# A change to a kernel

A Trainium2 kernel in Tile. Each change is traced through the code before it is run; then its result is given, and at the end why.

## The inputs

From the reference program:

~~~python
D_MODEL = 1024
BATCH = 1
SEQ = 512
DEPTH = 2
MLSTM_HEADS = 4
MLSTM_DH = 64
MLSTM_CHUNK = 64
CONV_K = 4
HGRN_HEADS = 4
HGRN_DK = 64
HGRN_DV = 64
HGRN_CHUNK = 32
SWA_Q_HEADS = 8
SWA_KV_HEADS = 2
SWA_DH = 64
WINDOW = 128
ROPE_THETA = 500000.0
ROT_DIM = SWA_DH // 4
D_FF = 4 * D_MODEL
PLE_DIM = 256
EPS = 1e-6
MLSTM_W = MLSTM_HEADS * MLSTM_DH
HGRN_KW = HGRN_HEADS * HGRN_DK
HGRN_VW = HGRN_HEADS * HGRN_DV
SWA_QW = SWA_Q_HEADS * SWA_DH
SWA_KVW = SWA_KV_HEADS * SWA_DH
MIX_W = MLSTM_W + HGRN_VW + SWA_QW
IN_SPLITS = (MLSTM_W, MLSTM_W, MLSTM_W, MLSTM_W, MLSTM_HEADS, MLSTM_HEADS,
             HGRN_KW, HGRN_KW, HGRN_VW, HGRN_VW, SWA_QW, SWA_KVW, SWA_KVW)
IN_W = 4 * MLSTM_W + 2 * MLSTM_HEADS + 2 * HGRN_KW + 2 * HGRN_VW + SWA_QW + 2 * SWA_KVW
HEAD_DIM = 64
MIX_WIDTH = D_MODEL
A_HEADS = 4
DIFF_QK_DIM = HEAD_DIM // 2
DIFF_V_DIM = HEAD_DIM
B_HEADS = 6
C_HEADS = 6
DILATED_PATTERNS = ((128, 1), (512, 4), (2048, 16))
Q_BLOCK = 128
D_FF_2 = 2816
def setup_inputs(seed=0):
    out = dict(first_inputs(seed))
    for name, value in second_inputs(seed + 1).items():
        if name != "x":
            out[name + "_2"] = value
    return out
def setup_inputs(seed=0):
    import zlib
    import numpy as np
    out = dict(_drawn_inputs(seed))
    spreads = {}
    factors = {'mlstm_conv_b': 6.907,
     'mlstm_norm_g': 3.499,
     'hgrn_lb_logits': 8.0,
     'hgrn_norm_g': 3.157,
     'swa_q_norm_g': 8.0,
     'swa_k_norm_g': 8.0,
     'swa_sinks': 5.84,
     'ple_norm_g': 7.245,
     'ple_post_norm_g': 2.716,
     'b_mod_2': 4.057,
     'g_attn_2': 8.0,
     'diff_lambda_2': 8.0,
     'subln_g_2': 36.64,
     'forget_bias_2': 30.765,
     'g_mlp_2': 8.0,
     'conv_b_2': 8.0,
     'g_final_2': 8.308}
    for name, (base, spread) in spreads.items():
        noise = np.random.default_rng([zlib.crc32(name.encode()), seed]).standard_normal(out[name].shape)
        drawn = base * np.exp(spread * noise) if base else spread * noise
        out[name] = jnp.asarray(drawn.astype(out[name].dtype))
    for name, factor in factors.items():
        out[name] = (out[name] * factor).astype(out[name].dtype)
    return out
~~~

## The kernel

This version passes the check below. Parts that the changes do not touch are left out, as marked.

~~~python
import math
from contextlib import ExitStack
import numpy as np
import concourse.bass as bass
import concourse.tile as tile
from concourse import mybir
F32 = mybir.dt.float32
F32R = mybir.dt.float32r
BF16 = mybir.dt.bfloat16
I32 = mybir.dt.int32
AF = mybir.ActivationFunctionType
ALU = mybir.AluOpType
AX = mybir.AxisListType
PSUM = bass.MemoryType.PSUM
DRAM = bass.MemoryType.DRAM
P = 128
S = 512
NT = S // P
D = 1024
NF = D // P
DEPTH = 2
EPS = 1e-6
SUB_EPS = 1e-5
BIG = -1.0e30
HSLOT = 1056
FULL = (slice(0, S),)
HALVES = (slice(0, S // 2), slice(S // 2, S))
N_TOK1 = (256, 256, 256, 264, 256, 256, 256)
O_SWA, O_MV, O_HI, O_MO, O_HG = 0, 768, 1032, 1288, 1544
NB1 = sum(N_TOK1)
ROW1G = 256 + 256 + 64 + 64 + 8
SWA_ORDER = (0, 4, 1, 5, 2, 6, 3, 7)
N_TOK2 = (192,) * 6 + (196, 194) + (256, 256, 256)
ROW2 = 128 + 64
DFF2 = 2816
NF2 = DFF2 // P
CH2 = (6, 6, 5, 5)
def _rows(ap, shape):
    return ap.broadcast_to(shape)
class Builder:
    def __init__(self, ctx, tc, d, out, cfg=None):
        self.tc, self.nc, self.d, self.out = tc, tc.nc, d, out
        self.cfg = cfg or {}
        nc = self.nc
        pool = lambda n, **k: ctx.enter_context(tc.tile_pool(name=n, bufs=1, **k))
        self.cp, self.gp, self.wp = pool("cp"), pool("gp"), pool("wp")
        self.pp, self.dp = pool("pp", space=PSUM), pool("dp", space=DRAM)
        cp = self.cp
        self.sets = ("A", "B")
        self.x = []
        for i in range(NF):
            t = cp.tile([P, S], F32, name=f"x{i}")
            nc.sync.dma_start(t, d["xT"][:, i * S:(i + 1) * S])
            self.x.append(t)
        self.ident = cp.tile([P, P], F32, name="ident")
        nc.gpsimd.dma_start(self.ident, d["c_ident"])
        self.ones = cp.tile([P, P], F32, name="ones")
        nc.vector.memset(self.ones, 1.0)
        self.mod = [cp.tile([P, 48], F32, name=f"mod{l}") for l in range(DEPTH)]
    def pool(self, name):
        return self.tc.tile_pool(name=name, bufs=1, reuse_waits="tile")
    def slot(self, which, dt=F32):
        return self.gp.tile([P, S], dt, name="slot" + which, tag=which, bufs=16)
    def tmp(self, pool):
        return pool.tile([P, S], F32, name="tmp", tag="tmp", bufs=4)
    def ps(self, tag, shape=(P, S), name=None):
        bufs = {"mm": 2, "S": 2, "T": 2, "o": 2}[tag]
        return self.pp.tile(list(shape), F32, name=name or "ps_" + tag, tag="ps_" + tag, bufs=bufs)
    def rsqrt(self, pool, out, src, scale, eps, n, name, part=P):
        nc = self.nc
        v = pool.tile([P, n], F32, name=name + "_v", tag="rs_v%d" % n, bufs=2)[:part]
        t = pool.tile([P, n], F32, name=name + "_t", tag="rs_t%d" % n, bufs=2)[:part]
        nc.vector.tensor_scalar(v, src, scale, eps, ALU.mult, ALU.add)
        oi = out.bitcast(I32)
        nc.vector.tensor_scalar(oi, v.bitcast(I32), 1, None, ALU.arith_shift_right)
        nc.vector.tensor_scalar(oi, oi, -1, 0x5F3759DF, ALU.mult, ALU.add)
        for _ in range(3):
            nc.vector.tensor_tensor(t, out, out, ALU.mult)
            nc.vector.scalar_tensor_tensor(t, t, -0.5, v, ALU.mult, ALU.mult)
            nc.vector.scalar_tensor_tensor(out, t, 1.5, out, ALU.add, ALU.mult)
    def split(self, hi, lo, src, eng=None):
        nc = self.nc
        nc.scalar.copy(hi, src)
        nc.vector.tensor_tensor(lo, src, hi.bitcast(F32), ALU.subtract)
    def wload(self, name, idx, n):
        nc, wp = self.nc, self.wp
        hs = []
        with self.tc.high_priority():
            for j in range(2):
                raw = wp.tile([P, HSLOT], F32, name="wr", tag="wr", bufs=3)[:, :n // 2]
                nc.sync.dma_start(raw, self.d[name][idx][:, j * n // 2:(j + 1) * n // 2])
                hi = wp.tile([P, HSLOT], F32R, name="wh", tag="wh", bufs=4)[:, :n // 2]
                lo = wp.tile([P, HSLOT], F32R, name="wl", tag="wl", bufs=4)[:, :n // 2]
                self.split(hi, lo, raw)
                hs.append((hi, lo))
        return hs
    def mm3(self, out, prs):
        nc = self.nc
        n = len(prs)
        for i, (ah, al, bh, bl) in enumerate(prs):
            nc.tensor.matmul(out, ah, bh, start=i == 0, stop=False)
            nc.tensor.matmul(out, ah, bl, start=False, stop=False)
            nc.tensor.matmul(out, al, bh, start=False, stop=i == n - 1)
    def feat_group(self, w, kt, ng, act, sink, m0=0, parts=FULL):
        for sl in parts:
            for m in range(ng):
                wh, wl = w[m // (ng // 2)]
                o = (m % (ng // 2)) * kt * P
                pt = self.ps("mm")[:, :sl.stop - sl.start]
                self.mm3(pt, [(wh[:, o + k * P:o + k * P + P], wl[:, o + k * P:o + k * P + P],
                               act[k][0][:, sl], act[k][1][:, sl]) for k in range(kt)])
                sink(m0 + m, pt, sl)
    def tok_group(self, w, kt, c, act, sink):
        for t in range(NT):
            pt = self.ps("mm")[:, :c]
            tt = slice(t * P, t * P + P)
            prs = []
            for k in range(kt):
                wh, wl = w[k // (kt // 2)]
                o = (k % (kt // 2)) * c
                prs.append((act[k][0][:, tt], act[k][1][:, tt], wh[:, o:o + c], wl[:, o:o + c]))
            self.mm3(pt, prs)
            sink(t, pt)
    def norm_stats(self, pool, xs, n, eps, name, parts=FULL, tag="n_R"):
        nc = self.nc
        acc = pool.tile([P, S], F32, name=name + "_acc", tag="n_acc", bufs=1)
        R = pool.tile([P, S], F32, name=name + "_R", tag=tag, bufs=1)
        rt = pool.tile([P, NT], F32, name=name + "_rt", tag="n_rt", bufs=2)
        for sl in parts:
            ts = range(sl.start // P, sl.stop // P)
            w = sl.stop - sl.start
            for i, x in enumerate(xs):
                if i == 0:
                    nc.scalar.activation(acc[:, sl], x[:, sl], AF.Square)
                    continue
                sq = self.tmp(pool)
                nc.scalar.activation(sq[:, sl], x[:, sl], AF.Square)
                if i < len(xs) - 1:
                    nc.vector.tensor_tensor(acc[:, sl], sq[:, sl], acc[:, sl], ALU.add)
            pt = self.ps("o")
            for t in ts:
                tt = slice(t * P, t * P + P)
                nc.tensor.matmul(pt[:, t:t + 1], acc[:, tt], self.ones[:, 0:1], start=True, stop=False)
                nc.tensor.matmul(pt[:, t:t + 1], sq[:, tt], self.ones[:, 0:1], start=False, stop=True)
            self.rsqrt(pool, rt[:, ts[0]:ts[-1] + 1], pt[:, ts[0]:ts[-1] + 1], 1.0 / n, eps, len(ts), name)
            dg = self.tmp(pool)
            for t in ts:
                nc.vector.tensor_scalar(dg[:, t * P:t * P + P], self.ident, rt[:, t:t + 1], None, ALU.mult)
            pr = self.ps("o")
            nc.tensor.matmul(pr[:, :w], self.ones, dg[:, sl], start=True, stop=True)
            nc.scalar.copy(R[:, sl], pr[:, :w])
        return R, rt
    def load_vec(self, pool, name, idx, shape, tag, bufs=1, dt=F32, bc=None, eng=None):
        t = pool.tile(shape, dt, name=tag, tag=tag, bufs=bufs)
        src = self.d[name] if idx is None else self.d[name][idx]
        if bc:
            src = src.partition_broadcast(bc)
        (eng or self.nc.gpsimd).dma_start(t, src)
        return t
    def hsplit(self, which, g):
        nc = self.nc
        act = []
        for i in range(NF):
            h, l = self.slot(which, F32R), self.slot(which, F32R)
            nc.scalar.activation(h, self.x[i], AF.Copy, scale=g[:, i:i + 1])
            nc.vector.scalar_tensor_tensor(l, self.x[i], g[:, i:i + 1], h.bitcast(F32), ALU.mult, ALU.subtract)
            act.append((h, l))
        return act
    def block1_consts(self, pool):
        nc, d = self.nc, self.d
        self.c_swam = self.load_vec(pool, "c_swam", None, [P, 256], "c_swam")
        self.c_lvl = self.load_vec(pool, "c_lvl", None, [P, 7 * 64], "c_lvl", dt=I32)
    def rope1(self, pool):
        nc = self.nc
        pos = pool.tile([P, NT], I32, name="pos")
        nc.gpsimd.dma_start(pos, self.d["posT"])
        inv = pool.tile([P, 8], F32, name="inv")
        nc.gpsimd.dma_start(inv, self.d["c_inv"].partition_broadcast(P))
        pf = pool.tile([P, NT], F32, name="pf")
        nc.vector.tensor_copy(pf, pos)
        ang = pool.tile([P, NT, 8], F32, name="ang")
        for t in range(NT):
            nc.vector.tensor_scalar(ang[:, t, :], inv, pf[:, t:t + 1], None, ALU.mult)
        ang2 = ang.rearrange("p t f -> p (t f)")
        k = pool.tile([P, NT * 8], F32, name="rk")
        r = pool.tile([P, NT * 8], F32, name="rr")
        magic = 1.5 * 2.0 ** 23
        nc.vector.tensor_scalar(k, ang2, 1.0 / (2 * math.pi), None, ALU.mult)
        nc.vector.tensor_scalar(k, k, magic, None, ALU.add)
        nc.vector.tensor_scalar(k, k, -magic, None, ALU.add)
        tp = 2 * math.pi
        c1 = 6.28125
        c2 = float(np.float32(np.round((tp - c1) * 2 ** 19) / 2 ** 19))
        c3 = float(np.float32(tp - c1 - c2))
        nc.vector.scalar_tensor_tensor(r, k, -c1, ang2, ALU.mult, ALU.add)
        nc.vector.scalar_tensor_tensor(r, k, -c2, r, ALU.mult, ALU.add)
        nc.vector.scalar_tensor_tensor(r, k, -c3, r, ALU.mult, ALU.add)
        lim = float(np.nextafter(np.float32(math.pi), np.float32(0)))
        rc = pool.tile([P, NT * 8], F32, name="rc")
        gt = pool.tile([P, NT * 8], F32, name="rg")
        nc.vector.tensor_scalar(rc, r, math.pi / 2, None, ALU.add)
        nc.vector.tensor_scalar(gt, rc, math.pi, None, ALU.is_gt)
        nc.vector.scalar_tensor_tensor(rc, gt, -tp, rc, ALU.mult, ALU.add)
        nc.vector.tensor_scalar(r, r, lim, -lim, ALU.min, ALU.max)
        nc.vector.tensor_scalar(rc, rc, lim, -lim, ALU.min, ALU.max)
        self.cc = pool.tile([P, NT, 16], F32, name="cc")
        self.ss = pool.tile([P, NT, 16], F32, name="ss")
        r3 = r.rearrange("p (t f) -> p t f", f=8)
        c3_ = rc.rearrange("p (t f) -> p t f", f=8)
        nc.scalar.activation(self.cc[:, :, 0:8], c3_, AF.Sin)
        nc.scalar.activation(self.ss[:, :, 8:16], r3, AF.Sin)
        nc.vector.tensor_copy(self.cc[:, :, 8:16], self.cc[:, :, 0:8])
        nc.vector.tensor_scalar(self.ss[:, :, 0:8], self.ss[:, :, 8:16], -1.0, None, ALU.mult)
    def block1_layer(self, l):
        with self.pool(f"b1m{l}") as mp:
            self.mixers1(l, mp)
        if self.cfg.get("stop") == ("mix1", l):
            return
        with self.pool(f"b1f{l}") as fp:
            self.mlp1(l, fp)
        self.sets = self.sets[::-1]
    def mixers1(self, l, mp):
        nc = self.nc
        X, Y = self.sets
        vec = self.load_vec(mp, "vec1", l, [P, 32], "vec1", eng=nc.scalar)
        fv = self.load_vec(mp, "feat1", l, [P, 28], "feat1")
        fb = self.load_vec(mp, "fbias1", l, [4, 1], "fbias1")
        act = self.hsplit(X, vec[:, 0:8])
        R, rt = self.norm_stats(mp, self.x, D, EPS, "n1")
        row = self.load_vec(mp, "row1g", l, [P, ROW1G], "row1g", bc=P)
        def bias(off, n):
            t = mp.tile([P, 264], F32, name="brow", tag="brow", bufs=2)[:, :n]
            nc.gpsimd.dma_start(t, self.d["row1"][l, off:off + n].partition_broadcast(P))
            return t
        def tok_sink(off, n, dst):
            b = bias(off, n)
            return lambda t, pt: nc.vector.scalar_tensor_tensor(dst(t), pt, rt[:, t:t + 1], b, ALU.mult, ALU.add)
        yf = {}
        def feat_sink(base):
            def sink(m, pt, sl):
                j = base + m
                if j < 4:
                    t = self.slot(Y)
                    y = t
                else:
                    t = mp.tile([P, S + 4], F32, name=f"yf{j}")
                    y = t[:, 4:S + 4]
                nc.vector.tensor_tensor(y, pt, R, ALU.mult)
                nc.scalar.activation(y, y, AF.Identity, bias=fv[:, j:j + 1])
                yf[j] = t
            return sink
        def feat(g):
            self.feat_group(self.wload("w_f1", l * 4 + g, 8 * 256), 8, 2, act, feat_sink(2 * g))
        ysw = [mp.tile([P, 768], F32, name=f"ysw{t}") for t in range(NT)]
        for g in range(3):
            w = self.wload("w_t1", l * 3 + g, 8 * 256)
            self.tok_group(w, 8, 256, act, tok_sink(g * 256, 256, lambda t, g=g: ysw[t][:, g * 256:g * 256 + 256]))
        if l == 0:
            self.rope1(self.c1)
        with self.pool(f"sw{l}") as sp:
            self.swa(l, mp, sp, ysw, row)
        feat(0)
        feat(1)
        yhi = [mp.tile([P, 256], F32, name=f"yhi{t}") for t in range(NT)]
        w = self.wload("w_hi1", l, 8 * 256)
        self.tok_group(w, 8, 256, act, tok_sink(O_HI, 256, lambda t: yhi[t]))
        hg = self.hgrn(l, mp, yf, yhi)
        next(hg)
        gm = [mp.tile([P, 256], F32, name=f"gm{t}") for t in range(NT)]
        gg = [mp.tile([P, 256], F32, name=f"gg{t}") for t in range(NT)]
        yv = [mp.tile([P, 4, 66], F32, name=f"yv{t}") for t in range(NT)]
        yg = [mp.tile([P, 8], F32, name=f"yg{t}") for t in range(NT)]
        w = self.wload("w_mv1", l, 8 * 264)
        bmv = bias(O_MV, 264)
        def mv_sink(t, pt):
            h3 = lambda ap: ap.rearrange("p (h e) -> p h e", e=64)
            nc.vector.scalar_tensor_tensor(yv[t][:, :, 0:64], h3(pt[:, 0:256]), rt[:, t:t + 1], h3(bmv[:, 0:256]),
                                           ALU.mult, ALU.add)
            nc.gpsimd.memset(yv[t][:, :, 64:66], 1.0)
            nc.vector.scalar_tensor_tensor(yg[t], pt[:, 256:264], rt[:, t:t + 1], bmv[:, 256:264], ALU.mult, ALU.add)
        self.tok_group(w, 8, 264, act, mv_sink)
        feat(2)
        feat(3)
        ctx = ExitStack()
        sp = ctx.enter_context(self.pool(f"ml{l}"))
        ml = self.mlstm(l, mp, sp, yf, yv, yg, fv, fb)
        next(ml)
        for _ in range(9):
            next(hg)
        for _ in range(4):
            next(ml)
        gh = row[:, 0:512]
        nc.vector.tensor_scalar(gh, gh, 0.5, None, ALU.mult)
        for name, off, dst, silu in (("w_hg1", O_HG, gg, True), ("w_mo1", O_MO, gm, False)):
            w = self.wload(name, l, 8 * 256)
            b = bias(off, 256)
            def gate_sink(t, pt, b=b, dst=dst, silu=silu):
                z = dst[t]
                nc.vector.scalar_tensor_tensor(z, pt, rt[:, t:t + 1], b, ALU.mult, ALU.add)
                th = self.tmp(mp)[:, 0:256]
                nc.scalar.activation(th, z, AF.Tanh, scale=0.5)
                if silu:
                    nc.vector.scalar_tensor_tensor(th, th, 1.0, z, ALU.add, ALU.mult)
                    nc.vector.tensor_tensor(z, th, gh[:, 256:512], ALU.mult)
                else:
                    nc.vector.scalar_tensor_tensor(z, th, 1.0, gh[:, 0:256], ALU.add, ALU.mult)
# ... lines 307 to 321 left out
    def to_feat(self, which, src, tag="T"):
        nc = self.nc
        pt = self.ps(tag)
        for t in range(NT):
            nc.tensor.transpose(pt[:, t * P:t * P + P], src[t], self.ident)
        h, lo = self.slot(which, F32R), self.slot(which, F32R)
        self.split(h, lo, pt)
        return h, lo
    def swa(self, l, mp, sp, ysw, row):
        nc, tc = self.nc, self.tc
        o = 512
        gq, gk, sinks = row[:, o:o + 64], row[:, o + 64:o + 128], row[:, o + 128:o + 136]
        gqk = sp.tile([P, 64], F32, name="gqk")
        nc.vector.tensor_tensor(gqk, gq, gk, ALU.mult)
        nc.vector.tensor_copy(gqk[:, 0:16], gk[:, 0:16])
        ssq = sp.tile([P, NT * 10], F32, name="sw_ssq")
# ... lines 338 to 343 left out
        rr = sp.tile([P, NT * 10], F32, name="sw_r")
        self.rsqrt(sp, rr, ssq, 1.0 / 64, EPS, NT * 10, "sw")
        rq8 = sp.tile([P, NT * 10], F32, name="sw_r8")
        nc.vector.tensor_scalar(rq8, rr, 0.125, None, ALU.mult)
        for t in range(NT):
# ... lines 349 to 355 left out
            a = sp.tile([P, 10, 16], F32, name="sw_a", tag="sw_a", bufs=2)
            b = sp.tile([P, 10, 16], F32, name="sw_b", tag="sw_b", bufs=2)
# ... lines 358 to 363 left out
        for f in range(5):
            pt = self.ps("T")
            for t in range(NT):
                nc.tensor.transpose(pt[:, t * P:t * P + P], ysw[t][:, f * P:f * P + P], self.ident)
# ... lines 368 to 370 left out
        for t in range(NT):
# ... lines 372 to 375 left out
            mx = sp.tile([P, 8], F32, name="sw_mx", tag="sw_mx", bufs=2)
            es = sp.tile([P, 8], F32, name="sw_es", tag="sw_es", bufs=2)
            den = sp.tile([P, 8], F32, name="sw_den", tag="sw_den", bufs=2)
            r8 = rq8[:, t * 10:t * 10 + 8]
            po = self.ps("o")
            for j in range(8):
                f, b, c1 = j // 2, (j % 2) * 64, slice(j, j + 1)
                pt = self.ps("S")[:, :w]
                nc.tensor.matmul(pt, qs[f][b:b + 64, tt], qs[4][b:b + 64, k0:k0 + w], start=True, stop=True)
                s = sp.tile([P, 256], F32, name="sw_s", tag="sw_s", bufs=4)[:, :w]
# ... lines 386 to 389 left out
                if j % 2 == 0:
                    tp = self.ps("T")
                for c in range(w // P):
                    o = (j % 2) * w + c * P
                    nc.tensor.transpose(tp[:, o:o + P], s[:, c * P:c * P + P], self.ident)
                if j % 2 == 1:
                    pT = sp.tile([P, S], F32, name="sw_pT", tag="sw_pT", bufs=2)
# ... lines 397 to 409 left out
    def hgrn(self, l, mp, yf, yhi):
        nc = self.nc
        X, Y = self.sets
        sp = mp
        if l > 0:
            lg = self.load_vec(sp, "lb1", None, [P, 4], "lb1")
            lt = sp.tile([P, 16], F32, name="lb_t")
# ... lines 417 to 430 left out
        one = sp.tile([P, 1], F32, name="hg_one")
        nc.vector.memset(one, 1.0)
        q_, k_, G_, qG, kt_, eE = [], [], [], [], [], []
        for i in range(2):
# ... lines 435 to 439 left out
            G = self.slot(Y)
# ... lines 441 to 458 left out
            ee = sp.tile([P, NT], F32, name=f"hg_ee{i}")
# ... lines 460 to 467 left out
            nc.vector.tensor_tensor(dk, dk, k[:, 0:3 * P], ALU.mult)
            pt = self.ps("T")
            for c in range(3):
                nc.tensor.transpose(pt[:, c * P:c * P + P], dk[:, c * P:c * P + P], self.ident)
            kt = sp.tile([P, 3 * P], F32, name=f"hg_kt{i}")
            nc.scalar.copy(kt, pt[:, 0:3 * P])
            q_.append(q); k_.append(k); G_.append(G); qG.append(qg); kt_.append(kt); eE.append(ee)
        st = [[None] + [sp.tile([P, P], F32, name=f"hg_st{i}{c}") for c in range(3)] for i in range(2)]
        for c in range(3):
            for i in range(2):
                nc.gpsimd.memset(st[i][c + 1], 0.0)
                pu = self.ps("o")
                nc.tensor.matmul(pu[:, 0:P], kt_[i][:, c * P:c * P + P], yhi[c][:, i * P:i * P + P],
                                 start=True, stop=True)
                for b in (0, 64):
# ... lines 483 to 485 left out
                    else:
                        nc.vector.scalar_tensor_tensor(new, st[i][c][b:b + 64, b:b + 64], eE[i][b:b + 64, c:c + 1], u,
                                                       ALU.mult, ALU.add)
        yield
        A = [self.slot(Y) for h in range(4)]
        Dg = [self.slot(Y) for hh in range(2)]
# ... lines 492 to 496 left out
        for lev in range(8):
# ... lines 498 to 520 left out
            for hh in range(2):
                b = hh * 64
                pt = self.ps("S")
                for i in range(2):
                    kk, qq = ops[i]
# ... lines 526 to 538 left out
                else:
                    nc.vector.copy_predicated(Dg[hh].rearrange("p (c t) -> p c t", t=64),
                                              lv[:, lev - 1:lev, :].broadcast_to([P, 8, 64]),
                                              pt.rearrange("p (c t) -> p c t", t=64))
            yield
        for hh in range(2):
            for i in range(2):
# ... lines 546 to 548 left out
                nc.scalar.copy(a3[64:128, :, 64:128], d3[64:128])
        yield
        oS = [self.slot(Y) for _ in range(2)]
        for c in range(NT):
            cs = slice(c * P, c * P + P)
            po = self.ps("o")
            for i in range(2):
                if c > 0:
# ... lines 557 to 562 left out
        ssq = sp.tile([P, 16], F32, name="hg_ssq")
# ... lines 564 to 567 left out
        r = sp.tile([P, 16], F32, name="hg_r")
        self.rsqrt(sp, r, ssq, 1.0 / 64, EPS, 16, "hg")
        self.hgo = oS, r
    def hgrn_out(self, gg):
        oS, r = self.hgo
        for t in range(NT):
            for h in range(4):
                g, o = gg[t][:, h * 64:h * 64 + 64], (t % 2) * 256 + h * 64
                self.nc.vector.scalar_tensor_tensor(g, oS[t // 2][:, o:o + 64], r[:, t * 4 + h:t * 4 + h + 1], g,
                                                    ALU.mult, ALU.mult)
    def mlstm(self, l, mp, sp, yf, yv, yg, fv, fb):
        nc = self.nc
        X, Y = self.sets
        pi, pf = self.ps("T"), self.ps("T")
        for t in range(NT):
            tt = slice(t * P, t * P + P)
            nc.tensor.transpose(pi[0:4, tt], yg[t][:, 0:4], self.ident)
            nc.tensor.transpose(pf[0:4, tt], yg[t][:, 4:8], self.ident)
        one = sp.tile([4, 1], F32, name="ml_one")
        nc.vector.memset(one, 1.0)
        f, e = [sp.tile([P, S], F32, name="ml_W", tag="ml_W", bufs=2)[0:4, :] for _ in range(2)]
        a, M = [sp.tile([P, S], F32, name=n, tag=n, bufs=1)[0:4, :] for n in ("ml_P0", "ml_Md")]
# ... lines 590 to 601 left out
        md = self.dp.tile([1, 4 * S], F32, name=f"ml_md{l}")
        nc.gpsimd.dma_start(md.rearrange("o (h s) -> (o h) s", h=4), M)
        pc = self.ps("T")
        for t in range(NT):
            tt = slice(t * P, t * P + P)
            nc.tensor.transpose(pc[:, t * 4:t * 4 + 4], a[:, tt], self.ident[0:4, 0:4])
            nc.tensor.transpose(pc[:, 16 + t * 4:20 + t * 4], nm[:, tt], self.ident[0:4, 0:4])
        ac = sp.tile([P, 32], F32, name="ml_ac")
        nc.vector.tensor_copy(ac, pc[:, 0:32])
        guard = sp.tile([P, 16], F32, name="ml_gd")
        nc.scalar.activation(guard, ac[:, 16:32], AF.Exp)
        cw, cb = fv[:, 8:24], fv[:, 24:28]
        cw2 = sp.tile([P, 16], F32, name="ml_cw")
        cb2 = sp.tile([P, 4], F32, name="ml_cb")
# ... lines 616 to 620 left out
        for i in (0, 2, 1, 3):
            y = yf[4 + i]
            nc.vector.memset(y[:, 0:4], 0.0)
            z = sp.tile([P, S], F32, name="ml_W", tag="ml_W", bufs=2)
# ... lines 625 to 628 left out
            th = sp.tile([P, S], F32, name="ml_W", tag="ml_W", bufs=2)
# ... lines 630 to 634 left out
        nS = sp.tile([P, NT, 4, 66], F32, name="ml_nS")
        self.mlo = nS, guard
        yield
        for h in range(4):
            b = (h % 2) * 64
# ... lines 640 to 643 left out
            Md = sp.tile([P, NT, P], F32, name="ml_Md", tag="ml_Md", bufs=1)
            nc.gpsimd.affine_select(Md, Mb.rearrange("p (c t) -> p c t", t=P), [[0, NT], [1, P]], ALU.is_ge, 1.0e30,
                                    base=0, channel_multiplier=-1)
            for j in range(NT):
                w = S - j * P
                js = slice(j * P, j * P + P)
                pt = self.ps("T")[:, :w]
                nc.tensor.matmul(pt, k[b:b + 64, js], q[b:b + 64, j * P:S], start=True, stop=True)
                W = sp.tile([P, S], F32, name="ml_W", tag="ml_W", bufs=2)[:, :w]
# ... lines 653 to 656 left out
                Pj = sp.tile([P, w], F32, name=f"ml_P{j}", tag=f"ml_P{j}", bufs=1)
                nc.vector.tensor_tensor(Pj, pt, W, ALU.mult)
                Ps.append(Pj)
            po = self.ps("T")
            for t in range(NT):
                for j in range(t + 1):
                    nc.tensor.matmul(po[:, t * 66:t * 66 + 66], Ps[j][:, (t - j) * P:(t - j) * P + P], yv[j][:, h, :],
                                     start=j == 0, stop=j == t)
            nc.scalar.copy(nS[:, :, h, :], po[:, 0:264].rearrange("p (t e) -> p t e", e=66))
            yield
    def mlstm_out(self, mp, sp, gm):
        nc = self.nc
        nS, guard = self.mlo
        num = nS.rearrange("p t h e -> p (t h) e")
        r = sp.tile([P, 16], F32, name="ml_r")
# ... lines 672 to 674 left out
        ssq = sp.tile([P, 16], F32, name="ml_ssq")
# ... lines 676 to 681 left out
        rs = sp.tile([P, 16], F32, name="ml_rs")
# ... lines 683 to 689 left out
    def mlp1(self, l, fp):
        nc, d = self.nc, self.d
        X, Y = self.sets
        vec = self.load_vec(fp, "vec1", l, [P, 32], "vec1")
        act = self.hsplit(Y, vec[:, 8:16])
        R, _ = self.norm_stats(fp, self.x, D, EPS, "n2")
# ... lines 696 to 698 left out
        def up(c):
            out = []
            def sink(m, pt, sl):
                r = self.tmp(fp)
                nc.scalar.activation(r, pt, AF.Relu)
                nc.vector.tensor_tensor(r, r, r, ALU.mult)
                h = fp.tile([P, S], F32R, name="m_h", tag="m_h", bufs=8)
                lo = fp.tile([P, S], F32R, name="m_l", tag="m_l", bufs=8)
                self.split(h, lo, r)
                out.append((h, lo))
            for g in range(2):
                self.feat_group(self.wload("w_up1", l * 16 + c * 2 + g, 8 * 256), 8, 2, act, sink)
            acts[c] = out
        self.silu_c(fp)
        yt = lambda: fp.tile([P, S], F32, name="yacc", tag="yacc", bufs=NF)
        yacc = [yt() for m in range(NF)]
        def down(c):
            def sink(m, pt, sl):
                if c == 0:
                    nc.scalar.copy(yacc[m], pt)
                else:
                    nc.vector.tensor_tensor(yacc[m], yacc[m], pt, ALU.add)
                if c == 7:
                    nc.vector.tensor_tensor(yacc[m], yacc[m], R2, ALU.mult)
                    nc.vector.tensor_tensor(self.x[m], self.x[m], yacc[m], ALU.add)
            for g in range(2):
                self.feat_group(self.wload("w_dn1", l * 16 + c * 2 + g, 4 * 512), 4, 4, acts[c], sink, 4 * g)
        up(0)
        for c in range(1, 8):
            up(c)
            self.mod_part(l, fp, (c - 1) * 6, c * 6)
            down(c - 1)
        pe = []
        for k in range(2):
            raw = self.tmp(fp)
            nc.gpsimd.dma_start(raw, d["pT"][l][:, k * S:k * S + S])
            h = fp.tile([P, S], F32R, name="p_h", tag="m_h", bufs=8)
            lo = fp.tile([P, S], F32R, name="p_l", tag="m_l", bufs=8)
            self.split(h, lo, raw)
            pe.append((h, lo))
        self.mod_part(l, fp, 42, 48)
        down(7)
        act = self.hsplit(X, vec[:, 16:24])
        ee = [yt() for m in range(NF)]
        self.feat_group(self.wload("w_pp1", l, 2 * 1024), 2, 8, pe, lambda m, pt, sl: nc.scalar.copy(ee[m], pt))
        R, _ = self.norm_stats(fp, self.x, D, EPS, "n3")
        def gsink(m, pt, sl):
            z = self.tmp(fp)[:, sl]
            nc.vector.tensor_tensor(z, pt, R[:, sl], ALU.mult)
            nc.scalar.activation(z, z, AF.Tanh, scale=0.5)
            nc.vector.scalar_tensor_tensor(ee[m][:, sl], z, 1.0, ee[m][:, sl], ALU.add, ALU.mult)
            nc.vector.tensor_tensor(self.x[m][:, sl], self.x[m][:, sl], ee[m][:, sl], ALU.add)
        Re, _ = self.norm_stats(fp, ee, D, EPS, "ne", tag="n_Re")
        gh = fp.tile([P, 8], F32, name="gpost_h")
        nc.vector.tensor_scalar(gh, vec[:, 24:32], 0.5, None, ALU.mult)
        for m in range(NF):
            nc.vector.scalar_tensor_tensor(ee[m], ee[m], gh[:, m:m + 1], Re, ALU.mult, ALU.mult)
        for g in range(4):
            self.feat_group(self.wload("w_pg1", l * 4 + g, 8 * 256), 8, 2, act, gsink, 2 * g,
                            HALVES if l == DEPTH - 1 and g == 3 else FULL)
    def silu_c(self, pool):
        nc = self.nc
        self.sc = self.load_vec(pool, "c_row", None, [P, D], "sc", bc=P)
        th = pool.tile([P, D], F32, name="sc_th", tag="wm", bufs=2)
        nc.scalar.activation(th, self.sc, AF.Tanh, scale=0.5)
        nc.vector.scalar_tensor_tensor(self.sc, th, 1.0, self.sc, ALU.add, ALU.mult)
        nc.vector.tensor_scalar(self.sc, self.sc, 0.5, None, ALU.mult)
    def mod_part(self, l, pool, j0, j1):
        nc = self.nc
        for j in range(j0, j1):
            w = pool.tile([P, D], F32, name="wm", tag="wm", bufs=2)
            nc.sync.dma_start(w, self.d["w_mod"][l][:, j * D:j * D + D])
            nc.vector.tensor_tensor_reduce(w, w, self.sc, 1.0, 0.0, ALU.mult, ALU.add, accum_out=self.mod[l][:, j:j + 1])
    def block2_consts(self, pool):
        nc = self.nc
        lv = lambda n, w: self.load_vec(pool, n, None, [P, w], n)
        self.c_caus = lv("c_caus", S)
        self.c_dil = lv("c_dil", S)
        self.ra = lv("c_ropea", NT * 64)
        self.rb = lv("c_ropeb", NT * 128)
        self.identb = pool.tile([P, P], BF16, name="identb")
        nc.scalar.copy(self.identb, self.ident)
        self.trib = pool.tile([P, P], BF16, name="trib")
        nc.scalar.copy(self.trib, self.c_caus[:, 3 * P:])
    def norm_mod(self, pool, which, g, shift, name):
        nc = self.nc
        act = [(self.slot(which, F32R), self.slot(which, F32R)) for _ in range(NF)]
        for sl in HALVES:
            R, _ = self.norm_stats(pool, self.x, D, EPS, name, (sl,))
            for i in range(NF):
                h, l = act[i][0][:, sl], act[i][1][:, sl]
                t = self.tmp(pool)[:, sl]
                nc.vector.scalar_tensor_tensor(t, self.x[i][:, sl], g[:, i:i + 1], R[:, sl], ALU.mult, ALU.mult)
                nc.scalar.activation(h, t, AF.Identity, bias=shift[:, i:i + 1])
                nc.vector.scalar_tensor_tensor(l, t, shift[:, i:i + 1], h.bitcast(F32), ALU.add, ALU.subtract)
        return act
    def block2_layer(self, l):
        nc = self.nc
        with self.pool(f"b2m{l}") as mp:
            vec = self.load_vec(mp, "vec2", l, [P, 64], "vec2")
            mod = self.mod[l]
            nc.vector.tensor_tensor(mod, mod, vec[:, 16:64], ALU.add)
            nc.vector.scalar_tensor_tensor(mod[:, 8:16], mod[:, 8:16], 1.0, vec[:, 0:8], ALU.add, ALU.mult)
            nc.vector.scalar_tensor_tensor(mod[:, 32:40], mod[:, 32:40], 1.0, vec[:, 8:16], ALU.add, ALU.mult)
            nc.vector.tensor_scalar(mod[:, 40:48], mod[:, 40:48], 0.5, None, ALU.mult)
            self.mixers2(l, mp)
        if self.cfg.get("stop") == ("mix2", l):
            return
        with self.pool(f"b2f{l}") as fp:
            self.mlp2(l, fp)
    def rope_group(self, mp, pt, t, tab, half, nh):
        nc = self.nc
        w = nh * 2 * half
        a = mp.tile([P, 256], F32, name="rp_a", tag="rp_a", bufs=6)[:, :w]
        b = mp.tile([P, 256], F32, name="rp_b", tag="rp_b", bufs=2)[:, :w]
        hv = lambda ap: ap.rearrange("p (h e) -> p h e", e=2 * half)
        base = t * 4 * half
        bc = lambda lo, hi: tab[:, base + lo:base + hi].unsqueeze(1).broadcast_to([P, nh, hi - lo])
        p3, a3, b3 = hv(pt), hv(a), hv(b)
        nc.vector.tensor_tensor(a3, p3, bc(0, 2 * half), ALU.mult)
        nc.vector.tensor_tensor(b3[:, :, 0:half], p3[:, :, half:], bc(2 * half, 3 * half), ALU.mult)
        nc.vector.tensor_tensor(b3[:, :, half:], p3[:, :, 0:half], bc(3 * half, 4 * half), ALU.mult)
        nc.gpsimd.tensor_tensor(a, a, b, ALU.add)
        return a
    def rope_proj(self, mp, w, act, tab, half, dst):
        nc = self.nc
        a = {}
        def sink(t, pt):
            a[t] = self.rope_group(mp, pt, t, tab, half, 128 // half)
        self.tok_group(w, 8, 256, act, sink)
        for f in range(2):
            tp = self.ps("mm")
            for t in range(NT):
                nc.tensor.transpose(tp[:, t * P:t * P + P], a[t][:, f * P:f * P + P], self.ident)
            nc.scalar.copy(dst[f], tp)
    def softmax_block(self, mp, q, k, t, in1, scale, tri=False, row=None):
        nc = self.nc
        w = (t + 1) * P
        pt = self.ps("S")[:, :w]
        nc.tensor.matmul(pt, q[:, t * P:w], k[:, 0:w], start=True, stop=not tri,
                         tile_position=None if row is None else (row, 0))
        if tri:
            nc.tensor.matmul(pt[:, t * P:w], self.identb, self.trib, start=False, stop=True)
        s = mp.tile([P, S], F32, name="at_s", tag="at_s", bufs=5)[:, :w]
        st = mp.tile([P, 2], F32, name="at_st", tag="at_st", bufs=8)
        nc.vector.tensor_tensor_reduce(s, pt, in1, 1.0, -3.0e38, ALU.add, ALU.max, accum_out=st[:, 0:1])
        nc.vector.tensor_scalar(st[:, 0:1], st[:, 0:1], -scale, None, ALU.mult)
        nc.scalar.activation(s, s, AF.Exp, bias=st[:, 0:1], scale=scale, accum_out=st[:, 1:2])
        return s, st[:, 1:2]
    def pv(self, mp, s, t, po, v):
        nc = self.nc
        w = (t + 1) * P
        tp = self.ps("T")
        for c in range(t + 1):
            nc.tensor.transpose(tp[:, c * P:c * P + P], s[:, c * P:c * P + P], self.ident)
        pT = mp.tile([P, S], F32, name="at_pT", tag="at_pT", bufs=3)[:, :w]
        nc.scalar.copy(pT, tp[:, :w])
        for c in range(t + 1):
            nc.tensor.matmul(po, pT[:, c * P:c * P + P], v(c), start=c == 0, stop=c == t)
    def mixers2(self, l, mp):
        nc = self.nc
        X, Y = self.sets
        mod = self.mod[l]
        lam_init = 0.8 - 0.6 * math.exp(-0.3 * l)
        row = self.load_vec(mp, "row2", l, [P, ROW2], "row2", bc=P)
        fb = self.load_vec(mp, "fbias2", l, [6, 1], "fbias2")
        act = self.norm_mod(mp, X, mod[:, 8:16], mod[:, 0:8], "n4")
        qk = [self.slot(Y) for m in range(6)]
        for g in range(3):
            w = self.wload("w_c2", l * 3 + g, 8 * 256)
            self.feat_group(w, 8, 2, act, lambda m, pt, sl: nc.scalar.copy(qk[m][:, sl], pt), 2 * g,
                            HALVES if g == 0 else FULL)
        yc = [mp.tile([P, 390], F32, name=f"yc{t}") for t in range(NT)]
        for name, c0, cn in (("w_va2", 0, 196), ("w_vb2", 196, 194)):
            w = self.wload(name, l, 8 * cn)
            self.tok_group(w, 8, cn, act, lambda t, pt: nc.scalar.copy(yc[t][:, c0:c0 + cn], pt))
        pf = self.ps("o")
        for t in range(NT):
            nc.tensor.transpose(pf[0:6, t * P:t * P + P], yc[t][:, 384:390], self.ident)
        f = mp.tile([6, S], F32, name="fg_f")
        e = mp.tile([6, S], F32, name="fg_e")
        one = mp.tile([6, 1], F32, name="fg_one")
        nc.vector.memset(one, 1.0)
        nc.vector.tensor_scalar(f, pf[0:6, :], fb[:, 0:1], None, ALU.add)
        nc.vector.scalar_tensor_tensor(e, f, -1.0, f, ALU.mult, ALU.min)
        nc.scalar.activation(e, e, AF.Exp)
        nc.scalar.activation(e, e, AF.Ln, bias=one)
        nc.vector.scalar_tensor_tensor(f, f, 0.0, e, ALU.min, ALU.subtract)
        nc.vector.tensor_tensor_scan(f, self.ones[0:6, 0:1].broadcast_to([6, S]), f, 0.0, ALU.mult, ALU.add)
        nc.vector.tensor_scalar(f, f, -8.0, None, ALU.mult)
        fd = self.dp.tile([1, 6 * S], F32, name=f"fg_d{l}")
        nc.gpsimd.dma_start(fd.rearrange("o (h s) -> (o h) s", h=6), f)
        for t in reversed(range(NT)):
            po = self.ps("o")
            den = mp.tile([P, 6], F32, name="at_den", tag="at_den", bufs=2)
            for h in range(6):
                fbt = mp.tile([P, S], F32, name="fg_b", tag="fg_b", bufs=3)
# ... lines 896 to 908 left out
        yb = [mp.tile([P, 384], F32, name=f"yb{t}") for t in range(NT)]
# ... lines 910 to 912 left out
        for t in reversed(range(NT)):
            po = self.ps("o")
            den = mp.tile([P, 6], F32, name="at_den", tag="at_den", bufs=2)
            for h in range(6):
# ... lines 917 to 928 left out
        ya = [mp.tile([P, 256], F32, name=f"ya{t}") for t in range(NT)]
# ... lines 930 to 933 left out
        lam = mp.tile([P, 4], F32, name="lam")
        junk = mp.tile([P, 32], F32, name="lam_j")
# ... lines 936 to 942 left out
        def attend(t):
            po = self.ps("o")
            den = mp.tile([P, 4], F32, name="df_den", tag="df_den", bufs=2)
            for h in range(4):
# ... lines 947 to 952 left out
                c = mp.tile([P, 1], F32, name="df_c", tag="df_c", bufs=4)
# ... lines 954 to 962 left out
            ssq = mp.tile([P, 4], F32, name="df_ssq", tag="df_ssq", bufs=2)
            nc.vector.tensor_reduce(ssq, sq, AX.X, ALU.add)
            r = mp.tile([P, 4], F32, name="df_r", tag="df_r", bufs=2)
# ... lines 966 to 971 left out
        def sink(m, pt, sl):
            nc.vector.scalar_tensor_tensor(self.x[m][:, sl], pt, mod[:, 16 + m:17 + m], self.x[m][:, sl],
                                           ALU.mult, ALU.add)
        for sl in HALVES:
# ... lines 976 to 983 left out
            for i in range(2):
                pt = self.ps("T")[:, 0:S // 2]
                for u, t in enumerate(ts):
                    nc.tensor.transpose(pt[:, u * P:u * P + P], yo[t][:, i * P:i * P + P], self.ident)
                self.split(aa[i][0][:, sl], aa[i][1][:, sl], pt)
            self.feat_group(wo, 2, 8, aa, sink, 0, (sl,))
    def mlp2(self, l, fp):
        nc = self.nc
        X, Y = self.sets
        mod = self.mod[l]
        cv = self.load_vec(fp, "conv2", l, [P, 4 * NF2], "conv2")
        act = self.norm_mod(fp, Y, mod[:, 32:40], mod[:, 24:32], "n5")
        acts = {}
        offs = np.cumsum((0,) + CH2)
        def up(c):
            out = []
            for j in range(offs[c], offs[c + 1]):
                w = self.wload("w_up2", l * NF2 + j, 8 * 256)
                cw = cv[:, 4 * j:4 * j + 4]
                gp = fp.tile([P, S + 2], F32, name="c_g", tag="c_g", bufs=2)
                z = self.tmp(fp)
                h = fp.tile([P, S], F32R, name="m_h", tag="m_h", bufs=12)
                lo = fp.tile([P, S], F32R, name="m_l", tag="m_l", bufs=12)
                nc.gpsimd.memset(gp[:, 0:2], 0.0)
                def sink(m, pt, sl):
                    a, b = sl.start, sl.stop
                    zz = z[:, sl]
                    if m == 0:
                        nc.scalar.copy(gp[:, a + 2:b + 2], pt)
                        nc.vector.tensor_scalar(zz, gp[:, a:b], cw[:, 0:1], cw[:, 3:4], ALU.mult, ALU.add)
                        nc.vector.scalar_tensor_tensor(zz, gp[:, a + 1:b + 1], cw[:, 1:2], zz, ALU.mult, ALU.add)
                        nc.vector.scalar_tensor_tensor(zz, gp[:, a + 2:b + 2], cw[:, 2:3], zz, ALU.mult, ALU.add)
                        th = self.tmp(fp)[:, sl]
                        nc.scalar.activation(th, zz, AF.Tanh, scale=0.5)
                        nc.vector.scalar_tensor_tensor(zz, th, 1.0, zz, ALU.add, ALU.mult)
                    else:
                        nc.vector.tensor_tensor(zz, zz, pt, ALU.mult)
                        self.split(h[:, sl], lo[:, sl], zz)
                self.feat_group(w, 8, 2, act, sink, 0, HALVES if j == 0 else FULL)
                out.append((h, lo))
            acts[c] = out
        def down(c):
            def sink(m, pt, sl):
                nc.vector.scalar_tensor_tensor(self.x[m][:, sl], pt, mod[:, 40 + m:41 + m], self.x[m][:, sl],
                                               ALU.mult, ALU.add)
            for g in range(4):
                w = self.wload(f"w_dn2_{CH2[c]}", l * CH2.count(CH2[c]) * 4 + (c % 2) * 4 + g, CH2[c] * 256)
                self.feat_group(w, CH2[c], 2, acts[c], sink, 2 * g, HALVES if c == 3 and g == 3 else FULL)
        up(0)
        for c in range(1, 4):
            up(c)
            down(c - 1)
        down(3)
    def final(self, pool):
        nc = self.nc
        g = self.load_vec(pool, "gfin", None, [P, 8], "gfin")
        for sl in HALVES:
            R, _ = self.norm_stats(pool, self.x, D, EPS, "nf", (sl,))
            for i in range(NF):
                o = pool.tile([P, S // 2], F32, name="fo", tag="fo", bufs=8)
                nc.vector.scalar_tensor_tensor(o, self.x[i][:, sl], g[:, i:i + 1], R[:, sl], ALU.mult, ALU.mult)
                nc.sync.dma_start(self.out[:, i * S + sl.start:i * S + sl.stop], o)
    def dump(self):
        for i in range(NF):
            self.nc.sync.dma_start(self.out[:, i * S:(i + 1) * S], self.x[i])
def build(tc, d, out, cfg=None):
    with ExitStack() as ctx:
        b = Builder(ctx, tc, d, out, cfg)
        cfg = cfg or {}
        with b.pool("b1c") as pool:
            b.c1 = pool
            b.block1_consts(pool)
            for l in cfg.get("l1", range(DEPTH)):
                b.block1_layer(l)
        if cfg.get("l1") == []:
            with b.pool("md") as pool:
                b.silu_c(pool)
                for l in range(DEPTH):
                    b.mod_part(l, pool, 0, 48)
        with b.pool("b2c") as pool:
            if cfg.get("l2", [0]):
                b.block2_consts(pool)
# ... lines 1066 to 1069 left out
        else:
            with b.pool("fin") as pool:
                b.final(pool)
def _grp(w, widths, kind):
    K, N = w.shape
    out, o = [], 0
    for c in widths:
        g = w[:, o:o + c].reshape(K // P, P, c).transpose(1, 0, 2)
        if kind == "f":
            g = g.reshape(P, K // P, c // P, P).transpose(0, 2, 1, 3)
        out.append(g.reshape(P, -1))
        o += c
    assert o == N
    return out
def _feat(v):
    return v.reshape(-1, P).T
def pack(inp):
    a = {k: np.asarray(v) for k, v in inp.items()}
# ... lines 1088 to 1184 left out
    f["c_lvl"] = np.concatenate(lv, 1).astype(np.int32)
    return {k: np.ascontiguousarray(v) for k, v in f.items()}
def kernel(**inputs):
    import concourse.bacc as bacc
    from concourse.bass_utils import run_bass_kernel_spmd
    arrays = pack(inputs)
    nc = bacc.Bacc("TRN2", target_bir_lowering=False, num_devices=1)
    d = {k: nc.dram_tensor(k, v.shape, mybir.dt.from_np(v.dtype), kind="ExternalInput").ap() for k, v in arrays.items()}
    out = nc.dram_tensor("outT", (P, NF * S), F32, kind="ExternalOutput").ap()
    with tile.TileContext(nc, schedule_with_timeline_sim=True) as tc:
        build(tc, d, out)
    r = run_bass_kernel_spmd(nc, [arrays], core_ids=[0])
    o = r.results[0]["outT"].reshape(P, NF, S).transpose(2, 1, 0).reshape(1, S, D)
    return np.ascontiguousarray(o)
~~~

## The check

Each version is built for the chip and then run in the instruction-level simulator with its race detector on. The run must end, and the outputs must be finite and agree with the reference within bounds. A version can fail by a data race, a semaphore race, a deadlock, NaN or inf, wrong values, a read of memory that it has not written, or a refusal by the build. The simulator fills memory that was never written with NaN and refuses most reads of bytes that still belong to an earlier tile. Tile gives a tile its slot at its first write; tiles of one tag take their slots in the order in which the code first writes them, while other ready work may be reordered; a deadlock over slots is found when the kernel is built.

## Change 1, to the kernel above

~~~diff
--- before.py
+++ after.py
@@ -64,7 +64,7 @@
     def tmp(self, pool):
         return pool.tile([P, S], F32, name="tmp", tag="tmp", bufs=4)
     def ps(self, tag, shape=(P, S), name=None):
-        bufs = {"mm": 2, "S": 2, "T": 2, "o": 2}[tag]
+        bufs = {'mm': 4, 'S': 2, 'T': 1, 'o': 1}[tag]
         return self.pp.tile(list(shape), F32, name=name or "ps_" + tag, tag="ps_" + tag, bufs=bufs)
     def rsqrt(self, pool, out, src, scale, eps, n, name, part=P):
         nc = self.nc
~~~

### Trace

1. The diff has one hunk, inside `ps`. The bank counts go from mm 2, S 2, T 2, o 2 to mm 4, S 2, T 1, o 1. No shape, index, engine or SBUF tag changes. The tags touched are `ps_mm`, `ps_T` and `ps_o`, and every user of `self.ps` is in reach.

2. PSUM space: a tile is [128, 512] F32, which is 2048 bytes or one bank. The sum is 4+2+1+1 = 8 banks against the 8 that the Trainium skill's PSUM page gives. The old sum was also 8. The allocation fits exactly.

3. `ps_mm` with four slots: `feat_group` and `tok_group` take one tile per group, start it with `start=i == 0` and hand it to `sink`. Tiles 0 to 3 take four banks, and tile 4 follows the release of one of them after its sink's read. Each tile has its own bank, so one group's start flag cannot clear another group's written-bits. More slots only loosen this tag.

4. `ps_o` with one slot, in `norm_stats`: `pt = self.ps("o")` is written by the two matmuls per t and read by `self.rsqrt(... pt[:, ts[0]:ts[-1] + 1] ...)`, whose first vector op copies it to `v`. Then `pr = self.ps("o")` needs `dg`, which comes from `rt`. The first write of `pr` thus follows the last read of `pt` through data alone. One bank serves.

5. `ps_o` elsewhere: in hgrn's state loop `pu` is written by one matmul and read by its update before the next `pu`. Trips (c=0,i=0), (1,0) and (2,1) each need one bank. In `swa`, `po` spans eight heads while the printed inner tiles are S and T. In mixers2, `pf` is read into `f` before the first `po`. No printed site needs two o tiles together.

6. `ps_T` with one slot, in `swa`: is `tp` allocated twice while live? It is taken at `j % 2 == 0`, filled at j=0 and j=1, and its closing lines are left out from 397. The loop's `pt` is an S tile. Per pair only one T tile exists, so j=0/1, 2/3 and 6/7 pass in turn.

7. `pv`: `tp` is filled, copied by `nc.scalar.copy(pT, tp[:, :w])`, then free. `to_feat` and hgrn's `dk` transposes have the same shape: fill, then evacuate. mlstm's j loop writes `pt`, reads it in `nc.vector.tensor_tensor(Pj, pt, W, ALU.mult)`, and only afterwards is `po` written. All need one bank.

8. mlstm opens with `pi, pf = self.ps("T"), self.ps("T")`. These are two T tiles. At t=0 the first transpose writes `pi[0:4, tt]` and takes the only bank. The next instruction, `nc.tensor.transpose(pf[0:4, tt], yg[t][:, 4:8], self.ident)`, is the first write of `pf` and needs a T slot. That slot comes free only after the last access of `pi`. At t=1 and t=3 `pi` is written again, in the code after `pf`'s first write.

9. Can reordering resolve it? The later `pi` transposes do not depend on `pf`, so they may be hoisted. What matters is `pi`'s reader, which lies in lines 590 to 601, left out. The printed context bears on it: `fb` is [4, 1], a single bias column, and `f, e` with `one` match mixers2's log-sigmoid chain on `pf`, followed by a scan. `a` and `M` are the stabiliser rows, later transposed into `ac`. In an mLSTM `a` is the input gate minus the cumulative log forget gate, so the natural read of `pi` combines it with `f`, which comes from `pf`.

10. With that read the cycle is closed: `pf` waits for `pi`'s release, `pi`'s release waits for the op making `a`, that op waits for `f`, and `f` waits for `pf`. No order breaks it. If the hidden lines first copied `pi` out alone, hoisting could save the build; the printed lines do not settle that.

11. Races and stale reads: Tile draws slot waits from the releases, so a smaller count gives waits and not overlapping use. No semaphore is hand-written, and no value or operand changes.

12. Weighing: space, operands and numbers are untouched. The one place that holds two T tiles together is `pi`/`pf` in mlstm, interleaved over four trips and probably joined at `a`. The forecast is a slot deadlock found at build, with the unseen read of `pi` as the remaining doubt.

Verdict before the run: it deadlocks (chance of passing: 12 in 100).

### Result

The version deadlocked.

~~~text
DeadlockException: Deadlock detected!
Tile ps_T_1766 (needed by I-1768, InstMatmult from kernel.py::585) is waiting for a slot of tag 'ps_T' (without tag= or offset=, a tile's tag is its name) of pool 'pp' (bufs=1); all of that tag's slots are held by ps_T_1765.
Tile ps_o_2850 (needed by I-2851, InstMatmult from kernel.py::557) is waiting for a slot of tag 'ps_o' (without tag= or offset=, a tile's tag is its name) of pool 'pp' (bufs=1); all of that tag's slots are held by ps_o_2844.
Tile wh_3256 (needed by I-3258, InstTensorCopy from kernel.py::83) is waiting for a slot of tag 'wh' (without tag= or offset=, a tile's tag is its name) of pool 'wp' (bufs=4); all of that tag's slots are held by wh_2932, wh_2938, wh_3072, wh_3078.
Tile wr_3336 (needed by I-3337, InstDMACopy from kernel.py::91) is waiting for a slot of tag 'wr' (without tag= or offset=, a tile's tag is its name) of pool 'wp' (bufs=3); all of that tag's slots are held by wr_3254, wr_3260, wr_3330.
If the tiles on a line above must be live at the same time, raise bufs= for their tag or give some of them another tag.
  line 1194, in kernel: with tile.TileContext(nc, schedule_with_timeline_sim=True) as tc:
~~~

## Trying a fix

Steps 8 to 10 found this fault: `ps_T_1765` is `pi`, `ps_T_1766` is `pf`, and I-1768 at line 585 writes `pf` first. The `ps_o`, `wh` and `wr` waits are likely consequences. The pair needs two banks; `ps_mm` now has four.

~~~diff
--- before.py
+++ after.py
@@ -579,5 +579,5 @@
         nc = self.nc
         X, Y = self.sets
-        pi, pf = self.ps("T"), self.ps("T")
+        pi, pf = self.ps("mm"), self.ps("T")
         for t in range(NT):
             tt = slice(t * P, t * P + P)
~~~

`pi` and `pf` no longer compete for a slot, so both can be filled before the likely joint read. Shapes and partitions stay, and the total stays 8 banks. While `pi` lives, three `ps_mm` slots serve the projections, whose tiles are taken singly. The new risk is a second holder of two T or o tiles in left-out lines, perhaps behind the `ps_o` wait at line 557; hgrn's printed loop suggests one tile per trip, so passing is likely. Chance of passing: 84 in 100.

The patched version passed the check.

The pass confirms that moving `pi` to an `mm` slot cures the fault for the check, with the change's bank counts kept; the patched version was not run on a chip. It gives up one `ps_mm` slot while `pi` lives. The read of `pi` in the left-out lines, called likely joint, stays a guess. The other waits vanished with the single o slot still in place, which fits their being consequences. No other printed place needs mending.

## Why change 1 failed

The rule that decides is that a tile takes its slot at its first write, in code order for one tag, and that with all slots held this write waits for a release; it comes from the account of Tile under "The check" and from the message. Before the change `"T": 2` protected the line `pi, pf = self.ps("T"), self.ps("T")`, since both tiles could be live together.

On a chip. The build stops while the instructions are being ordered, so no program exists and nothing reaches a chip.

The trace in hindsight. Step 8 decided it: it named the `pi`/`pf` pair and the exact instruction that waits. Step 9 is false where it says "`a` and `M` are the stabiliser rows, later transposed into `ac`": the printed transposes into `pc` read `a` and `nm`, while `M` goes by DMA to `md`. The finding does not rest on that. Steps 9 and 10 guessed at the left-out reader of `pi`. The failing result settles that no reordering rescued the build, but does not show which read closes the cycle. The bank sum in step 2, 4+2+1+1 = 8, is right. Step 5's clearance of `ps_o` agrees with the patched version's single o slot, although the message lists that tag among the stalled tiles. The patched version also bears out steps 6 and 7: one T slot serves the remaining sites.

To carry over. When a change lowers a tag's `bufs`, search for places where a tile of that tag is first written before the last use, in the code, of an earlier one, as with `pi` and `pf` after `pi, pf = self.ps("T"), self.ps("T")`. Count those tiles as live together unless every remaining use of the earlier tile can be moved ahead of that first write.
